# A change to a kernel

A Trainium2 kernel in Tile. Each change is traced through the code before it is run; then its result is given, and at the end why.

## The inputs

From the reference program:

~~~python
D_MODEL = 1024
BATCH = 1
SEQ = 256
DEPTH = 2
D_FF = 4 * D_MODEL
NORM_EPS = 1e-6
N_EVEN = (DEPTH + 1) // 2
N_ODD = DEPTH // 2
GDN_HEADS = 8
GDN_HEAD_DIM = 64
GDN_WIDTH = GDN_HEADS * GDN_HEAD_DIM
GDN_CONV = 4
GDN_CHUNK = 64
SC_WIDTH = D_MODEL - GDN_WIDTH
SC_CONV = 3
EVEN_IN = 4 * GDN_WIDTH + 2 * GDN_HEADS + 3 * SC_WIDTH
NSA_HEADS = 16
NSA_HEAD_DIM = D_MODEL // NSA_HEADS
NSA_KV_GROUPS = 4
NSA_HPG = NSA_HEADS // NSA_KV_GROUPS
NSA_KV_WIDTH = NSA_KV_GROUPS * NSA_HEAD_DIM
CMP_BLOCK = 32
CMP_STRIDE = 16
CMP_HIDDEN = 256
SEL_BLOCK = 64
N_SELECT = 16
WINDOW = 512
Q_BLOCK = 128
ODD_IN = NSA_HEADS * NSA_HEAD_DIM + 6 * NSA_KV_WIDTH + 3 * NSA_HEADS
ROPE_THETA = 500000.0
ROPE_DIM = NSA_HEAD_DIM // 4
kernel_name = 'hybrid_gdn_shortconv_nsa_trunk'
_drawn_inputs = setup_inputs
def setup_inputs(seed: int = 0) -> dict:
    key = jax.random.key(seed)
    ks = jax.random.split(key, 24)
    f32 = jnp.float32
    def nrm(k, shape, scale):
        return jax.random.normal(k, shape, f32) * scale
    def gain(k, shape):
        return 1.0 + 0.01 * jax.random.normal(k, shape, f32)
    dt = jnp.exp(jax.random.uniform(ks[9], (N_EVEN, GDN_HEADS), f32, math.log(1e-3), math.log(0.1)))
    return {
        'x': nrm(ks[0], (BATCH, SEQ, D_MODEL), 1.0),
        'mix_norm': gain(ks[1], (DEPTH, D_MODEL)),
        'mlp_norm': gain(ks[2], (DEPTH, D_MODEL)),
        'w_up': nrm(ks[3], (DEPTH, D_MODEL, D_FF), D_MODEL ** -0.5),
        'w_down': nrm(ks[4], (DEPTH, D_FF, D_MODEL), D_FF ** -0.5),
        'final_norm': gain(ks[5], (D_MODEL,)),
        'ev_w_in': nrm(ks[6], (N_EVEN, D_MODEL, EVEN_IN), D_MODEL ** -0.5),
        'ev_qkv_conv': nrm(ks[7], (N_EVEN, GDN_CONV, 3 * GDN_WIDTH), GDN_CONV ** -0.5),
        'ev_a_log': jnp.log(jax.random.uniform(ks[8], (N_EVEN, GDN_HEADS), f32, 1.0, 16.0)),
        'ev_dt_bias': dt + jnp.log(-jnp.expm1(-dt)),
        'ev_o_norm': gain(ks[10], (N_EVEN, GDN_HEAD_DIM)),
        'ev_sc_conv': nrm(ks[11], (N_EVEN, SC_CONV, SC_WIDTH), SC_CONV ** -0.5),
        'ev_w_out': nrm(ks[12], (N_EVEN, GDN_WIDTH + SC_WIDTH, D_MODEL), D_MODEL ** -0.5),
        'od_w_in': nrm(ks[13], (N_ODD, D_MODEL, ODD_IN), D_MODEL ** -0.5),
        'od_cmp_pos': nrm(ks[14], (N_ODD, CMP_BLOCK, NSA_HEAD_DIM), 0.1),
        'od_cmp_k_w1': nrm(ks[15], (N_ODD, CMP_BLOCK * NSA_HEAD_DIM, CMP_HIDDEN), (CMP_BLOCK * NSA_HEAD_DIM) ** -0.5),
        'od_cmp_k_w2': nrm(ks[16], (N_ODD, CMP_HIDDEN, NSA_HEAD_DIM), CMP_HIDDEN ** -0.5),
        'od_cmp_v_w1': nrm(ks[17], (N_ODD, CMP_BLOCK * NSA_HEAD_DIM, CMP_HIDDEN), (CMP_BLOCK * NSA_HEAD_DIM) ** -0.5),
        'od_cmp_v_w2': nrm(ks[18], (N_ODD, CMP_HIDDEN, NSA_HEAD_DIM), CMP_HIDDEN ** -0.5),
        'od_w_out': nrm(ks[19], (N_ODD, NSA_HEADS * NSA_HEAD_DIM, D_MODEL), D_MODEL ** -0.5),
    }
def setup_inputs(seed=0):
    import zlib
    import numpy as np
    out = dict(_drawn_inputs(seed))
    spreads = {}
    factors = {'mix_norm': 11.58,
     'mlp_norm': 155.218,
     'final_norm': 157.98,
     'ev_o_norm': 200.0,
     'od_cmp_pos': 200.0,
     'od_cmp_k_w1': 23.24,
     'od_cmp_k_w2': 23.472,
     'od_w_in': 7.627,
     'od_cmp_v_w1': 8.0,
     'od_cmp_v_w2': 8.0,
     'od_w_out': 7.572}
    for name, (base, spread) in spreads.items():
        noise = np.random.default_rng([zlib.crc32(name.encode()), seed]).standard_normal(out[name].shape)
        drawn = base * np.exp(spread * noise) if base else spread * noise
        out[name] = jnp.asarray(drawn.astype(out[name].dtype))
    for name, factor in factors.items():
        out[name] = (out[name] * factor).astype(out[name].dtype)
    return out
~~~

## The kernel

This version passes the check below. Parts that the changes do not touch are left out, as marked.

~~~python
from contextlib import ExitStack
import numpy as np
import concourse.bass as bass
import concourse.bacc as bacc
import concourse.tile as tile
from concourse import mybir
from concourse.bass_utils import run_bass_kernel_spmd
F32 = mybir.dt.float32
F32R = mybir.dt.float32r
BF16 = mybir.dt.bfloat16
I32 = mybir.dt.int32
AF = mybir.ActivationFunctionType
OP = mybir.AluOpType
AX = mybir.AxisListType
PSUM = bass.MemoryType.PSUM
D = 1024
T = 256
KT = D // 128
# ... lines 19 to 21 left out
CH = 4096
UN = 1024
# ... lines 24 to 26 left out
STORE, GST = (0, 2, 4, 6, 8), (2,)
# ... lines 28 to 34 left out
TICK, BUSY = 10240 / 3, 1500.0
MAIN, SPLIT, SHARE, LIMIT, FLOOR, CAP, SPARE = 9, 0.5, 0.5, 300, -1500.0, 4000.0, 1
ORDER1 = ('kk', 'q0', 'kc', 'vg', 'cmp', 'q1', 'wo')
def _fm(w, ko):
    a = w.reshape(KT, 128, 4, 128)
    a = a.transpose(1, 0, 2, 3) if ko else a.transpose(1, 2, 0, 3)
    return a.reshape(128, CH)
def _plan():
    w = UN, (1,) * 4
    l1 = []
    for k in ORDER1:
        l1 += {'vg': [(560, (1,) * 8)], 'cmp': [(0, (UN,) * 8)], 'wo': [w, w]}.get(k, [w])
    return [(UN // 2, FIRST), (528, (1,) * 8)] + [w] * 7 + [w] * 16 + l1 + [w] * 16
def _layout(i):
    ev = i['ev_w_in'][0]
    od = i['od_w_in'][0]
    chunks = []
    seg = lambda w, a, b: w[:, a:b]
    tok = lambda w: w.reshape(KT, 128, -1).transpose(1, 0, 2).reshape(128, -1)
    first = [_fm(seg(ev, 512, 1024), not TOK_FIRST)]
    first.append(tok(np.concatenate([seg(ev, 1536, 1792), seg(ev, 2048, 2056),
                                      seg(ev, 1792, 2048), seg(ev, 2056, 2064)], axis=1)))
    chunks.extend(first[::-1] if TOK_FIRST else first)
# ... lines 58 to 65 stand in the diff
            chunks.append(_fm(up[:, c * 512:(c + 1) * 512], c == 0))
        d4 = dn.reshape(32, 128, 8, 128).transpose(2, 1, 0, 3)
        for m in range(8):
            chunks.append(d4[m].reshape(128, CH))
    mlp(0)
    part = {'kc': [_fm(seg(od, 1024, 1536), ORDER1[0] == 'kc')]}
    ks, vs, kw, vw = [od[:, a:a + 256] for a in (1536, 1792, 2048, 2304)]
    kk = np.stack([ks.reshape(D, 2, 128), kw.reshape(D, 2, 128)], axis=2)
    part['kk'] = [_fm(kk.reshape(D, 512), ORDER1[0] == 'kk')]
    gl = od[:, 2560:].reshape(D, 4, 4, 3).transpose(0, 3, 2, 1).reshape(D, 48)
    vg = np.concatenate([vs, gl[:, :24], vw, gl[:, 24:]], axis=1)
    part['vg'] = [tok(vg)]
    part['cmp'] = [np.stack([i[n][0].reshape(16, 128, 256) for n in ('od_cmp_k_w1', 'od_cmp_v_w1')], axis=2)
                   .transpose(1, 0, 2, 3).reshape(128, 2 * CH)]
    q = od[:, :1024].reshape(D, 2, 2, 4, 64).transpose(0, 3, 1, 2, 4).reshape(D, 1024)
# ... lines 81 to 87 stand in the diff
    par = {}
    col = lambda v: v.reshape(-1, 128).T
    rep = lambda v: np.broadcast_to(v.reshape(1, -1), (128, v.size))
    par['wn'] = np.concatenate([col(v) for v in (i['mix_norm'][0], i['mlp_norm'][0], i['mix_norm'][1],
                                                 i['mlp_norm'][1], i['final_norm'])], axis=1)
    par['ident'] = np.eye(128)
    par['hsel'] = np.kron(np.eye(2), np.ones((64, 1)))
    par['taps'] = i['ev_qkv_conv'][0].reshape(4, 12, 128).transpose(2, 1, 0).reshape(128, 48)
# ... lines 96 to 101 left out
    par['lvl'] = np.concatenate([((b[:, None] // s) % 2 == 1) & (c[None, :] // s == b[:, None] // s - 1)
                                 for s in (1, 2, 4, 8, 16)], axis=1)
    par['i32'] = b[:, None] == c[None, :]
    par['onorm'] = rep(i['ev_o_norm'][0])
    par['sctap'] = i['ev_sc_conv'][0].reshape(3, 4, 128).transpose(2, 1, 0).reshape(128, 12)
# ... lines 107 to 109 left out
    one, zero = np.ones((48, T)), np.zeros((48, T))
    par['rc'] = np.tile(np.concatenate([cs, cs, one]), (2, 1))
# ... lines 112 to 116 left out
    par['pos'] = i['od_cmp_pos'][0].reshape(16, 2, 64).transpose(1, 2, 0).reshape(128, 16)
    for nm, k in (('w2k', 'od_cmp_k_w2'), ('w2v', 'od_cmp_v_w2')):
        par[nm] = i[k][0].reshape(2, 128, 64).transpose(1, 0, 2).reshape(128, 128)
# ... lines 120 to 122 left out
    for k, v in par.items():
# ... lines 124 to 126 left out
        parts.append(v)
    xt = i['x'][0].reshape(T, KT, 128).transpose(2, 1, 0).reshape(128, KT * T)
    c32 = lambda a: np.ascontiguousarray(a, dtype=np.float32)
    flat = []
    for c, (n, split) in zip(chunks, _plan(), strict=True):
        for per in split:
            k = per * n or per
            flat.append(np.ravel(c[:, :k]))
            c = c[:, k:]
    return c32(np.concatenate(flat)), c32(xt), c32(np.concatenate(parts, axis=1)), off
class Order:
    OUT = {None: 0.0, 'PE': 175.0, 'V': 10.0, 'A': 10.0, 'G': 10.0, 'D': 1200.0}
    IN = {'PE': 43.0, 'V': 23.0, 'A': 23.0, 'G': 68.0, 'D': 60.0}
    OVER = {'PE': 0.0, 'V': 80.0, 'A': 95.0, 'G': 40.0, 'D': 0.0}
    def __init__(self, banks):
        self.free = {k: 1500.0 for k in self.IN}
# ... lines 143 to 149 stand in the diff
        c = self.cur
        if prio is None:
            prio = 1 if c is None or c.prio in (MAIN, SPLIT) else c.prio
        s = Stream(gen, prio, c)
        self.streams.append(s)
        self._next(s, None)
    def flag(self, name):
        self.flags.setdefault(name, self._now())
    def _now(self):
        c = self.cur
        return max(c.hold, c.t + self.OUT[c.last])
    def release(self, bank):
        self.banks.append((self._now(), self.held.pop(id(bank))[0]))
    def give(self, name):
        self.tokens[name].append(self._now())
    def _lag(self, s, eng):
        return 0.0 if eng == s.last else self.OUT[s.last] + self.IN[eng]
    def spend(self, eng, cost, cols=0.0, port=False):
        c = self.cur
        start = max(self.free[eng], c.hold + self.IN[eng], c.t + self._lag(c, eng))
        if eng == 'PE':
            tick = int(start / TICK)
            if self.cols.get(tick - 1, 0.0) < BUSY:
                cost *= 2
            self.cols[tick] = self.cols.get(tick, 0.0) + cols
            gap = min(start - self.free[eng], 3000.0)
            self.debt = min(max(FLOOR, self.debt + SHARE * 2.4 * (cost + gap) - cols), CAP)
        elif eng == 'G':
            start = max(start, self.port[2])
            self.port[:2] = start, start + cost
        elif port:
            if self.port[0] - cost < start < self.port[1]:
                start = self.port[1]
            self.port[2] = start + cost
# ... lines 184 to 189 stand in the diff
    def _next(self, s, value):
        prev, self.cur = self.cur, s
        try:
            s.want = s.gen.send(value)
        except StopIteration:
            self.streams.remove(s)
        self.cur = prev
    def _start(self, s):
        w = s.want
        if isinstance(w, str):
            return max(self.free[w], s.hold + self.IN[w], s.t + self._lag(s, w)), w
        if isinstance(w, dict):
            now = lambda e: max(self.free[e], s.hold + self.IN[e], s.t + self._lag(s, e))
            e = min(w, key=lambda e: now(e) + w[e])
            return now(e), e
        if w[0] == 'flag':
            at = self.flags.get(w[1])
        elif w[0] == 'bank':
            k = self.spare if s.prio == MAIN else 0
            at = sorted(self.banks)[k][0] if len(self.banks) > k else None
        else:
            at = min(self.tokens.setdefault(w[1], [0.0] * w[2]), default=None)
        return None if at is None else max(s.t, s.hold, at), at
    def run(self):
        while self.streams:
            best = None
            for i, s in enumerate(self.streams):
                t, at = self._start(s)
                prio = -1 if s.prio == MAIN and self.debt > self.limit else s.prio
                if t is not None:
                    key = t + (0.0 if isinstance(s.want, tuple) else YIELD[min(int(prio), 2)]), prio, i
                    if best is None or key < best[0]:
                        best = key, s, at
            assert best, [s.want for s in self.streams]
            _, s, at = best
            w, value = s.want, None
            if isinstance(w, (str, dict)):
                value = at
            else:
                s.hold = max(s.hold, at)
                if w[0] == 'bank':
                    slot = min(self.banks)
# ... lines 232 to 237 stand in the diff
class Stream:
    def __init__(self, gen, prio, parent):
        self.gen, self.prio, self.want = gen, prio, None
        self.t, self.last, self.hold = (parent.t, parent.last, parent.hold) if parent else (0.0, None, 0.0)
TABLES = {AF.Exp: ('e',), AF.Ln: ('l',), AF.Silu: ('s',), AF.Tanh: ('e', 's')}
class Timed:
    def __init__(self, order, name, eng):
        self.order, self.name, self.eng = order, name, eng
    def __getattr__(self, op):
        f = getattr(self.eng, op)
        def call(*a, **k):
            r = f(*a, **k)
            self.order.spend(self.name, *self.cost(op, a, k))
# ... lines 251 to 266 left out
    def other(self, op, a, k, aps, size):
# ... lines 268 to 288 left out
        need = TABLES.get(a[2] if op == 'activation' else None)
        swap = 0.0
        if need and self.order.table not in need:
            self.order.table, swap = need[0], 1283.0
        return (swap + (150 if aps[1].space == PSUM else 188) + 0.85 * n + 95 * isinstance(k.get('scale'), bass.AP)
                + 190 * ('accum_out' in k)),
# ... lines 295 to 301 stand in the diff
    with ExitStack() as ctx, tc.manual_schedule():
        _build(ctx, nc, tc, wts, xin, parin, out, off)
def view(bank, *shape):
    v = bank[:, :int(np.prod(shape))]
    names = "abcd"[:len(shape)]
    return v.rearrange("p (%s) -> p %s" % (" ".join(names), " ".join(names)), **dict(zip(names, shape)))
def _build(ctx, nc, tc, wts, xin, parin, out, off):
    e = Ctx()
    order = e.order = Order(8)
    V, A, PE, G = e.eng = [Timed(order, n, x) for n, x in (('V', nc.vector), ('A', nc.scalar), ('PE', nc.tensor),
                                                           ('G', nc.gpsimd))]
    e.nc, e.tc, e.off = nc, tc, off
    spawn, flag, release = order.spawn, order.flag, order.release
    pool = lambda name, bufs=1, **k: ctx.enter_context(tc.tile_pool(name=name, bufs=bufs, **k))
    const = pool("const")
    stage = pool("stage", SB)
    unitp = pool("unit")
    actp = pool("act", 1)
    tmp = e.tmp = pool("tmp", 2)
    psum = pool("ps", space=PSUM)
    order.get_bank = lambda i: psum.tile([128, 512], F32, name=f"b{i}")
    npar = off['rc'][0]
    par = const.tile([128, npar], F32, name="par")
# ... lines 325 to 335 stand in the diff
        b = yield BANK
        for _ in range(WARM):
            yield 'PE'
            PE.matmul(b, w[:, :128], w, start=True, stop=True)
        release(b)
    pieces, units, left, raw, place = [], [], [], [], []
    at = slot = 0
    for n, split in _plan():
        fits = 2 if 0 < n * max(split) <= UN // 2 else 1
        for j in range(len(split)):
            place.append((slot + j // fits, j % fits * (UN // 2)))
        slot = place[-1][0] + 1
        left += [0] * (slot - len(left))
        for per in split:
            if n:
                units += [(len(pieces), u * n, n) for u in range(per)]
            else:
                raw.append(len(pieces))
            left[place[len(pieces)][0]] += per
            pieces.append((at, per * n or per))
            at += 128 * pieces[-1][1]
    staged, made, taken = {}, {}, [0]
    def get(dst, src, k, name):
        yield 'D'
        nc.sync.dma_start(dst, src)
        order.spend('D', k * 512 / 330)
        flag(name)
# ... lines 363 to 366 left out
    def loads():
        cut = off['ident'][0]
        before = {P2: [get(par[:, cut:], parin[:, cut:npar], npar - cut, 'par2')],
                  RT: [get(e.rtab, parin[:, npar:].rearrange("p (a t) -> p a t", a=2), 2 * T, 'rtab')]}
# ... lines 371 to 373 left out
        before[HEAD] = head + before.get(HEAD, [])
        for p, (pos, k) in enumerate(pieces):
            for g in before.get(p, ()):
                yield from g
            slot, o = place[p]
# ... lines 379 to 385 left out
    def splits(first):
        for i in range(first, len(units), 2):
# ... lines 388 to 393 left out
            hi = unitp.tile([128, UN + 64], F32R, name=f"uh{i % UB}", tag=f"uh{i % UB}")[:, 32:32 + UN]
            lo = unitp.tile([128, UN + 64], F32R, name=f"ul{i % UB}")[:, :UN]
# ... lines 396 to 408 left out
        G.dma_start(lo.bitcast(F32), src, accum_op=OP.add)
        order.later(DLAT)
        split_done(i)
    def split_done(i):
        slot = place[units[i][0]][0]
# ... lines 414 to 417 left out
    def unit(keep=1):
        n = taken[0]
        taken[0] += 1
        if n >= keep:
            flag(f'ud{n - keep}')
        yield 'flag', f'u{n}'
        return made[n]
# ... lines 425 to 429 left out
    e.unit, e.unit_done = unit, lambda back: flag(f'ud{taken[0] - back}')
    P = e.P = lambda k: par[:, off[k][0]:off[k][0] + off[k][1]]
# ... lines 432 to 453 left out
    def mm256(acc, hi, lo, xh, xl, first, last):
        PE.matmul(acc, hi, xh, start=first, stop=False)
        PE.matmul(acc, hi, xl, start=False, stop=False)
        PE.matmul(acc, lo, xh, start=False, stop=last)
    e.mm512, e.mm256 = mm512, mm256
    def banks(n):
        r = []
        for _ in range(n):
            b = yield BANK
            r.append(b)
        return r
    e.banks = banks
    def proj_ko(norm, evac, wide=True, prio=None, per=2):
        accs = yield from banks(4)
        def piece(k, m, u):
            at = k % per * 512 + m * 128
            s = slice(at, at + 128)
            hi, lo = u
            if wide:
                mm512(accs[m], hi[:, s], lo[:, s], norm.x[:, k], k == 0, k == KT - 1)
            else:
                mm256(accs[m][:, :T], hi[:, s], lo[:, s], norm.x[:, k, 0], norm.x[:, k, 1], k == 0, k == KT - 1)
# ... lines 476 to 495 left out
    def proj_m(x, n, evac, wide=False):
        for m in range(n):
            hi, lo = yield from unit()
# ... lines 499 to 508 left out
    def proj_tok(norm, half, finish, prio=None):
        accs = yield from banks(4)
        for k in range(KT):
            hi, lo = yield from unit()
# ... lines 513 to 521 left out
    def proj_out(x, ready, nxt):
        accs = yield from banks(4)
        for k in range(KT - 2):
            yield from ready(k)
            hi, lo = yield from unit()
            for m in range(8):
                if m % GO == 0:
                    yield 'PE'
                s = slice(m * 128, m * 128 + 128)
                mm256(view(accs[m // 2], 2, T)[:, m % 2], hi[:, s], lo[:, s], *x(k), k == 0 and m % 2 == 0, False)
        us = []
        for k in (KT - 2, KT - 1):
            yield from ready(k)
            u = yield from unit(1 + len(us))
            us.append(u)
        def evac(m, acc):
            yield 'V'
            V.tensor_add(X[:, m - 1:m + 1], X[:, m - 1:m + 1], view(acc, 2, T))
            release(acc)
            spawn(nxt.ready(m - 1))
            spawn(nxt.ready(m))
        for m in range(8):
            for k in (KT - 2, KT - 1):
                yield 'PE'
                hi, lo = us[k - KT + 2]
                s = slice(m * 128, m * 128 + 128)
                mm256(view(accs[m // 2], 2, T)[:, m % 2], hi[:, s], lo[:, s], *x(k), False, k == KT - 1 and m % 2 == 1)
# ... lines 549 to 554 stand in the diff
        tb = tmp.tile([128, T], F32, name="tb", bufs=3)
        A.activation(tb, acc[:, T:], AF.Copy)
        yield 'V'
        V.tensor_add(dst, acc[:, :T], tb)
        release(acc)
    def hilo(hi, lo, src):
        yield 'A'
        A.activation(hi, src, AF.Copy)
        yield 'V'
        V.tensor_sub(lo, src, hi.bitcast(F32))
    def rsqrt(dst, v, n):
        t = tmp.tile([128, 16], F32, name="rqt", bufs=3)[:, :n]
        V.tensor_scalar(dst.bitcast(I32), v.bitcast(I32), -0.5, float(0x5f3759df), op0=OP.mult, op1=OP.add)
        V.tensor_mul(t, dst, dst)
        V.tensor_mul(t, t, v)
        V.scalar_tensor_tensor(t, t, -10 / 3, t, op0=OP.add, op1=OP.mult)
        V.scalar_tensor_tensor(dst, t, 5.0, dst, op0=OP.add, op1=OP.mult)
        V.tensor_mul(t, dst, dst)
        V.scalar_tensor_tensor(t, t, -27 / 1024, v, op0=OP.mult, op1=OP.mult)
        V.scalar_tensor_tensor(dst, t, 9 / 16, dst, op0=OP.add, op1=OP.mult)
    e.addab, e.hilo, e.rsqrt = addab, hilo, rsqrt
    class Norm:
        def __init__(self, idx, last=False):
            self.idx, self.last = idx, last
# ... lines 579 to 581 left out
        def ready(self, m):
            w = self.w[:, m:m + 1]
            if self.acc is None:
                self.acc = tmp.tile([128, T], F32, name="nacc", bufs=1)
                if not self.last:
                    x = actp.tile([128, KT * 2 * T + 64], F32R, name="x")[:, 16:16 + KT * 2 * T]
                    self.x = x.rearrange("p (k a t) -> p k a t", k=KT, a=2)
            if not self.last:
                pick = yield dict(A=400, V=261 + (XBIAS if self.idx else XB0))
                if pick == 'A':
                    A.activation(self.x[:, m, 0], X[:, m], AF.Copy, scale=w)
                else:
                    V.tensor_scalar(self.x[:, m, 0], X[:, m], w, None, op0=OP.mult)
                yield 'V'
                V.scalar_tensor_tensor(self.x[:, m, 1], X[:, m], w, self.x[:, m, 0].bitcast(F32),
                                       op0=OP.mult, op1=OP.subtract)
                flag(f'n{self.idx}x{m}')
            self.begun += 1
            first = self.begun == 1
            if not first:
                yield 'take', 'sq', 3
            yield 'A'
            self.count += 1
            last = self.count == KT
            sq = self.acc if first else tmp.tile([128, T], F32, name="sq", bufs=3)
            A.activation(sq, X[:, m], AF.Square)
            if first:
                flag(f'n{self.idx}first')
            else:
                yield 'flag', f'n{self.idx}first'
                if last:
                    yield 'flag', f'n{self.idx}sum'
                    spawn(self.finish(sq), 0)
                else:
                    pick = yield dict(V=334) if not self.idx else dict(G=687)
                    (V if pick == 'V' else G).tensor_add(self.acc, self.acc, sq)
                    order.give('sq')
                    self.sums += 1
                    if self.sums == KT - 2:
                        flag(f'n{self.idx}sum')
            if self.last:
                yield 'G'
                G.tensor_mul(X[:, m], X[:, m], w.to_broadcast([128, T]))
                flag(f'xw{m}')
        def finish(self, sq):
            if not self.last:
                yield 'V'
                V.tensor_add(self.acc, self.acc, sq)
                order.give('sq')
            parts = [self.acc, sq] if self.last else [self.acc]
# ... lines 632 to 637 stand in the diff
                              stop=(t == 1 and x is parts[-1]))
            yield 'V'
            ms = tmp.tile([128, 2], F32, name="ms")
            V.tensor_scalar(ms, ss[:, :2], 1.0 / D, EPS, op0=OP.mult, op1=OP.add)
            release(ss)
            self.col = const.tile([128, 2], F32, name="ncol", bufs=2)
            rsqrt(self.col, ms, 2)
# ... lines 645 to 650 stand in the diff
                self.rows = rb[:, :T]
                flag('rows')
            yield 'A'
            self.rbc = const.tile([128, T], F32, name="rbc", bufs=2)
            A.activation(self.rbc, rb[:, :T], AF.Copy)
            if not self.last:
                release(rb)
            flag(f'norm{self.idx}')
    def main():
        n0 = Norm(0)
        def start(m):
            yield 'flag', f'x{m}'
            yield 'flag', 'par'
            yield from n0.ready(m)
        for m in range(KT):
# ... lines 666 to 670 left out
        order.limit, order.spare = 1e9, SPARE1
# ... lines 672 to 674 left out
        n4 = Norm(4, last=True)
        yield from mlp(e, n3, n4)
        def store(i, a, b):
            for m in range(a, b):
                yield 'flag', f'xw{m}'
            eng = 'G' if i in GST else 'V'
# ... lines 681 to 683 left out
            (G if eng == 'G' else V).tensor_mul(X[:, a:b], X[:, a:b], rows[:, None, :].to_broadcast([128, b - a, T]))
# ... lines 685 to 693 left out
def mlp(e, n, nxt):
    tc, tmp, X, order = e.tc, e.tmp, e.X, e.order
    V, A, PE, G = e.eng
    with tc.tile_pool(name="up", bufs=1) as up:
        U = up.tile([128, 32, 2, T], F32R, name="U")
        def evac(base):
            def f(m, acc):
                yield 'take', 'mlp', 3
                yield 'A'
                t = tmp.tile([128, T], F32, name="t", bufs=3)
                A.activation(t, acc[:, :T], AF.Relu)
                order.release(acc)
                u = up.tile([128, T], F32, name="u", bufs=3)
                A.activation(u, t, AF.Square)
                A.activation(U[:, base + m, 0], u, AF.Copy)
                yield 'V'
                V.tensor_sub(U[:, base + m, 1], u, U[:, base + m, 0].bitcast(F32))
                order.flag(f'U{n.idx}.{base + m}')
                order.give('mlp')
            return f
        yield from e.proj_ko(n, evac(0), wide=False)
# ... lines 715 to 732 left out
        for m in range(KT):
            acc = yield BANK
            for k in range(32):
                if k % 8 == 0:
                    hi, lo = yield from e.unit()
# ... lines 738 to 743 left out
def layer0(e, n, nxt):
    nc, tc, tmp, X, P, ident, order = e.nc, e.tc, e.tmp, e.X, e.P, e.ident, e.order
    V, A, PE, G = e.eng
    rsqrt, hilo, banks = e.rsqrt, e.hilo, e.banks
    spawn, flag, release, give = order.spawn, order.flag, order.release, order.give
    with ExitStack() as ctx:
        p1 = ctx.enter_context(tc.tile_pool(name="g1", bufs=1))
        p2 = ctx.enter_context(tc.tile_pool(name="g2", bufs=2))
        m4 = ctx.enter_context(tc.tile_pool(name="m4", bufs=1))
# ... lines 753 to 873 left out
        def conv_evac(m0, dst, done, pool=(), twice=False):
            left = [4]
            def evac(m, acc):
                yield 'flag', 'norm0'
                kind = 'pool' if m in pool else 'conv'
                yield 'take', kind, 2
                yield 'V'
                pre = padded(kind)
                V.tensor_mul(pre[:, 4:], acc[:, :T], n.rbc)
                release(acc)
                yield 'take', 'cv' + kind, CVB[kind]
                c = p2.tile([128, T], F32, name="cv" + kind, bufs=CVB[kind])
                w = taps[:, m0 + m]
                if m in pool:
                    yield from pool_conv(c, pre, w, 4)
                else:
                    pick = yield TAP
                    if pick == 'A':
                        A.activation(c, pre[:, 4:], AF.Copy, scale=w[:, 3:4])
                    else:
                        V.tensor_scalar(c, pre[:, 4:], w[:, 3:4], None, op0=OP.mult)
                    for j in range(3):
                        yield 'V'
                        V.scalar_tensor_tensor(c, pre[:, 1 + j:1 + j + T], w[:, j:j + 1], c, op0=OP.mult, op1=OP.add)
                give(kind)
                if twice:
                    yield 'A'
                    A.activation(dst[:, m], c, AF.Tanh, scale=0.5)
                    yield 'V'
                    V.scalar_tensor_tensor(dst[:, m], dst[:, m], 1.0, c, op0=OP.add, op1=OP.mult)
                else:
                    yield 'flag', 'E1'
                    if GZ:
                        yield 'flag', 'eg'
                    yield 'A'
                    A.activation(dst[:, m], c, AF.Silu)
                give('cv' + kind)
                left[0] -= 1
                if not left[0]:
                    flag(done)
# ... lines 914 to 969 left out
        def invert(c):
# ... lines 971 to 984 left out
            def step(shift, mask=None):
                yb = yield BANK
# ... lines 987 to 1047 left out
        def solve(c, rhs):
            x = big(f"x{c}")
            lb, hb = yield from banks(2)
            lo, hi = view(lb, 8, 64), view(hb, 8, 64)
# ... lines 1052 to 1058 left out
            yb = yield BANK
# ... lines 1060 to 1129 left out
        ya = []
        def output(c):
# ... lines 1132 to 1161 left out
            ss = tmp.tile([128, 8], F32, name="oss")
# ... lines 1163 to 1172 left out
            if c == 0:
                p1.tile([128, 40], F32, name="gap1")
                ya.extend(p1.tile([128, 4, T], F32R, name=f"ya{a}", tag=("kb", "yl")[a]) for a in range(2))
# ... lines 1176 to 1180 left out
        yb = []
        sc = {}
        def cg_evac(m, acc):
            if m == 0:
# ... lines 1185 to 1187 left out
                sc['cg'] = p1.tile([128, 4, T], F32, name="CG", tag="vf")
                sc['r2'] = tmp.tile([128, T], F32, name="r2", bufs=1)
# ... lines 1190 to 1209 left out
        def bg_evac(m, acc):
# ... lines 1211 to 1213 left out
            if not yb:
                yb.extend(m4.tile([128, 4, T], F32R, name=f"yb{a}") for a in range(2))
            yield 'V'
            t = p2.tile([128, T], F32, name="bgt", tag="lsq")
            V.tensor_mul(t, acc[:, :T], sc['cg'][:, m])
            release(acc)
            yield from hilo(yb[0][:, m], yb[1][:, m], t)
            give('bg')
            flag(f'yb{m}')
# ... lines 1223 to 1237 left out
        yield from e.proj_m(n.x, 4, bg_evac)
        def ready(k):
            if k < 4:
                yield 'flag', f'yb{k}'
# ... lines 1242 to 1248 stand in the diff
    hilo, banks = e.hilo, e.banks
    spawn, flag, release, give = order.spawn, order.flag, order.release, order.give
    with ExitStack() as ctx:
        p1 = ctx.enter_context(tc.tile_pool(name="a1", bufs=1))
        p2 = ctx.enter_context(tc.tile_pool(name="a2", bufs=2))
        small = lambda nm, *sh: p1.tile([128, *sh], F32, name=nm)
        KC = p1.tile([128, 2, 4, 128], F32, name="kc", tag="px1_4")
        rtab, rope = e.rtab, small("rope", 2, T)
        rs8, hcol = small("rs8", 2), small("hcol", 2)
        swap = [(i + 8) % 16 if i < 16 else i for i in range(32)]
        KD = p1.tile([128, 2, 2, 2, T], F32R, name="KD")
        KL = p1.tile([128, 2, 2, T], F32R, name="KL")
        VT, gate = small("VT", 2, 2, 256), small("gate", 2, 48)
        gates = gate.rearrange("p t (b i g) -> p t b i g", b=3, i=4)
        KCB = small("KCB", 2, 2, 16)
        VCB = [small(f"VCB{p}", 128) for p in range(2)]
        VCB2 = [[p1.tile([128, 128], F32R, name=f"vcb{p}{a}") for a in range(2)] if CL else VCB[p] for p in range(2)]
        hv = small("hv", 2, 4, 32)
        ohl = [None] * 4
        pcs = [small(f"pc{b}", 2, 4, 32) for b in range(2)]
        cneg = P('cneg').rearrange("p (t n) -> p t n", t=2)
        valid = P('valid').rearrange("p (t n) -> p t n", t=2)
        def clear():
            yield 'G'
            for t in (*VCB, *pcs, KCB, hv):
                G.memset(t, 0.0)
            flag('cleared')
        def scales():
            yield 'flag', 'norm2'
            yield 'V'
            for t, f in ((rs8, 0.125), (hcol, 0.5)):
                V.tensor_scalar(t, n.col, f, None, op0=OP.mult)
            flag('scales')
            yield 'G'
# ... lines 1283 to 1285 left out
            V.tensor_scalar(rtab, rope, 0.125, None, op0=OP.mult)
            flag('ropeq')
        def copy(dst, src, eng):
            n = int(np.prod(src.shape[1:]))
            ps = src.space == PSUM
            pick = yield dict(A=(52 if ps else 95) + 0.83 * n, V=68 + (1.04 if ps else 0.52) * n) if PK else eng
# ... lines 1292 to 1308 left out
        p1.tile([128, 16], F32, name="gap1")
# ... lines 1310 to 1321 left out
        def ks_evac(m, acc):
# ... lines 1323 to 1336 left out
            own = [slice(64 * s, 64 * s + 64) for s in range(2)]
            for s in range(2):
                yield from copy(KD[own[s], s, m // 2, m % 2], t[own[s]], 'A')
            for s in range(2):
                yield from copy(KD[own[1 - s], s, m // 2, m % 2], t[own[s]], 'V')
            yield 'V'
            for s in range(2):
                V.tensor_sub(KL[own[s], m // 2, m % 2], t[own[s]], KD[own[s], s, m // 2, m % 2].bitcast(F32))
            give('ks')
            flag(f'ks{m}')
        def v_evac(accs):
            yield 'flag', 'scales'
            for t in range(2):
                for b in range(2):
                    yield 'A'
                    a = accs[2 * t + b]
# ... lines 1353 to 1356 left out
            V.tensor_scalar(gate, gate, 0.5, 0.5, op0=OP.mult, op1=OP.add)
            flag('VT')
        def compress():
            for i in range(2):
                yield 'flag', f'blocks{i}'
            hb = yield BANK
# ... lines 1363 to 1373 left out
        def compressed(hb):
# ... lines 1375 to 1381 left out
            tb = yield BANK
# ... lines 1383 to 1421 left out
        def attend(i, p, QQ, use):
            u = 2 * i + p
            yield 'take', f'slot{u % SLOTS}', 1
# ... lines 1425 to 1431 left out
            (V if pick == 'V' else G).tensor_mul(r, QQ[:, p], rtab[:, 0])
# ... lines 1433 to 1437 left out
            yield 'take', 'qr', 3
            qr = p2.tile([128, 2, T], F32R, name="qr", bufs=3)
            own = [slice(64 * s, 64 * s + 64) for s in range(2)]
            for s in range(2):
                yield from copy(qr[own[s], s], r[own[s]], 'A')
            yield 'V'
            for s in range(2):
                V.tensor_sub(qr[own[1 - s], s], r[own[s]], qr[own[s], s].bitcast(F32))
            give('rope')
            nm, den = (p2.tile([128, 2, 2, 2], F32, name=k, bufs=SLOTS) for k in ("nm", "den"))
            PX = [p1.tile([128, 2, 2, 128 * (t + 1)], F32, name=f"px{t}_{u % SLOTS}") for t in range(2)]
            for b in range(2):
# ... lines 1450 to 1469 stand in the diff
        def soften(u, s, t, bank, sc, PX, nm, den):
            yield 'V'
            V.tensor_reduce(nm[:, t, s], sc, axis=AX.X, op=OP.max, negate=True)
            for b in range(2):
                yield 'A'
                A.activation(PX[t][:, s, b], sc[:, b], AF.Exp, bias=nm[:, t, s, b:b + 1],
# ... lines 1476 to 1481 stand in the diff
                for s in range(2):
                    yield 'flag', f'px{u}.{s}{t}'
            yield 'flag', 'VT'
            yield 'V'
            V.reciprocal(den, den)
            V.tensor_mul(den, den, gates[:, :, 1:3, i, 2 * p:2 * p + 2].rearrange("p t b g -> p t g b"))
            for b in range(2):
                for s in range(2):
                    for t in range(2):
                        x, w, n = PX[t][:, s, b], den[:, t, s, b:b + 1], 128 * (t + 1)
                        pick = yield dict(V=128 + 0.52 * n, A=145 + 0.83 * n, G=160 + 2.09 * n) if PW else 'V' if t else 'G'
                        if pick == 'V':
                            V.tensor_scalar(x, x, w, None, op0=OP.mult)
# ... lines 1495 to 1500 left out
        def compare(i, QQ, use):
            yield 'flag', 'cmp0'
            yield 'take', 'compare', 2
            cb = yield BANK
            cs = view(cb, 2, 2, 32)
# ... lines 1506 to 1534 left out
            pb = yield BANK
            pt = view(pb, 2, 128)
# ... lines 1537 to 1550 left out
        def combine(i, p, PX):
            u = 2 * i + p
            yield 'flag', f'pw{u}.0'
            ob = yield BANK
            O = ob[:, :T]
            turns, spreads = [4], [2]
            for b in range(2):
                yield 'flag', f'pw{u}.{b}'
                tss = [None, None]
                for s in range(2):
                    spawn(turn(u, b, s, PX, tss, turns))
                spawn(spread(i, p, b, tss, O, spreads))
            yield 'flag', f'pv{u}'
            yield 'flag', 'cmp1'
            yield 'flag', f'pct{i}'
            yield 'PE'
            pct, left = pcts[i]
            if CL:
                x = pct.rearrange("p a t q -> p a (t q)")
                e.mm256(O, *VCB2[p], x[:, 0], x[:, 1], False, True)
# ... lines 1571 to 1575 left out
            if ohl[i] is None:
                ohl[i] = p1.tile([128, 2, 2, T], F32R, name=f"ohl{i}", tag=f"ohl{i}")
            yield from hilo(ohl[i][:, 0, p], ohl[i][:, 1, p], O)
            release(ob)
            flag(f'o{u}')
        def turn(u, b, s, PX, tss, left):
            tb = yield BANK
# ... lines 1583 to 1588 stand in the diff
            left[0] -= 1
            if not left[0]:
                give(f'slot{u % SLOTS}')
            ts = p2.tile([128, 384], F32, name="pts", tag="pts", bufs=PTS)
            yield from copy(ts, tp, 'V' if s else 'A')
            release(tb)
            tss[s] = ts
            flag(f'ts{u}.{b}{s}')
        def spread(i, p, b, tss, O, left):
# ... lines 1598 to 1600 left out
            for s in range(2):
                g = 2 * p + s
                PE.matmul(O[64 * s:64 * s + 64], VT[:, 0, b, g * 64:g * 64 + 64], tss[s][:, :256],
                          start=left[0] == 2, stop=False)
            for s in range(2):
                g = 2 * p + s
                PE.matmul(O[64 * s:64 * s + 64, 128:], VT[:, 1, b, g * 64:g * 64 + 64], tss[s][:, 256:],
# ... lines 1608 to 1612 left out
        cur = {}
        def q_evac(base):
            def f(m, acc):
                i, p = divmod(base + m, 2)
                if p == 0:
                    yield 'take', 'QQ', 3
                    cur[i] = p2.tile([128, 2, T], F32, name="QQ", bufs=3), [3], [2]
# ... lines 1620 to 1635 left out
        for k in ORDER1:
            if k in ('kc', 'kk'):
                evac, wide = (kc_evac, False) if k == 'kc' else (ks_evac, False)
                if k == ORDER1[0]:
                    yield from e.proj_ko(n, evac, wide=wide)
                else:
                    yield from e.proj_m(n.x, 4, evac, wide=wide)
            elif k == 'vg':
                yield from e.proj_tok(n, 280, v_evac)
            elif k == 'cmp':
                yield from compress()
            elif k in ('q0', 'q1'):
# ... lines 1648 to 1654 stand in the diff
    nc = bacc.Bacc("TRN2", target_bir_lowering=False, num_devices=1)
    arrays, aps = {}, []
    for name, a in (("wts", wts), ("xt", xt), ("par", par)):
        arrays[name] = a
        aps.append(nc.dram_tensor(name, a.shape, mybir.dt.from_np(a.dtype), kind="ExternalInput").ap())
    out = nc.dram_tensor("out_0_dram", (128, KT, T), F32, kind="ExternalOutput").ap()
# ... lines 1661 to 1664 left out
    return np.ascontiguousarray(o.transpose(2, 1, 0).reshape(1, T, D))
~~~

## The check

Each version is built for the chip and then run in the instruction-level simulator with its race detector on. The run must end, and the outputs must be finite and agree with the reference within bounds. A version can fail by a data race, a semaphore race, a deadlock, NaN or inf, wrong values, a read of memory that it has not written, or a refusal by the build. The simulator fills memory that was never written with NaN and refuses most reads of bytes that still belong to an earlier tile. Tile gives a tile its slot at its first write; tiles of one tag take their slots in the order in which the code first writes them, while other ready work may be reordered; a deadlock over slots is found when the kernel is built. The race detector takes semaphore waits and drains, with what follows from them, as order. Queue order serves between TensorE's matmuls and transposes, except in the row-tile case below; on another engine it does not order a compute instruction's write after an earlier compute instruction's read, whatever the distance. It also counts as data races, when nothing orders them, two engines on one PSUM bank and 32-partition quadrant, reads included; two matmuls from different row tiles of one tiling mode into one bank and quadrant; and two Pool instructions in which different Q7 cores both read or both write the same 16 partitions, the cores being counted from each operand's start partition. A wait on an engine's compute instruction covers its earlier compute instructions. Most reads of SBUF or PSUM bytes last written under another tensor's name are refused, padding included.

## Change 1, to the kernel above

~~~diff
--- before.py
+++ after.py
@@ -58,8 +58,11 @@
     for c in (1024, 0, 2576, 3088, 2064):
         chunks.append(_fm(seg(ev, c, c + 512), False))
     eo = i['ev_w_out'][0].reshape(2, 4, 128, 1024)
-    for h in (1, 0):
-        chunks.append(eo[h].transpose(1, 0, 2).reshape(128, CH))
+    if HALF[0]:
+        a = eo[::-1].reshape(8, 128, 2, 512).transpose(2, 1, 0, 3)
+        chunks.extend(a.reshape(2, 128, CH))
+    else:
+        chunks.extend(eo[h].transpose(1, 0, 2).reshape(128, CH) for h in (1, 0))
     def mlp(l):
         up, dn = i['w_up'][l], i['w_down'][l]
         for c in range(8):
@@ -81,7 +84,8 @@
     for c in range(2):
         part[f'q{c}'] = [_fm(q[:, c * 512:(c + 1) * 512], False)]
     wo = i['od_w_out'][0].reshape(2, 2, 4, 64, 1024).transpose(2, 0, 1, 3, 4).reshape(1024, 1024)
-    part['wo'] = [h.transpose(1, 0, 2).reshape(128, CH) for h in wo.reshape(2, 4, 128, 1024)]
+    part['wo'] = [h.transpose(1, 0, 2).reshape(128, CH) for h in
+                  (wo.reshape(8, 128, 2, 512).transpose(2, 0, 1, 3) if HALF[1] else wo.reshape(2, 4, 128, 1024))]
     for k in ORDER1:
         chunks.extend(part[k])
     mlp(1)
@@ -143,7 +147,7 @@
         self.port = [0.0, 0.0, 0.0]
         self.streams, self.cur, self.flags = [], None, {}
         self.banks = [(0.0, i) for i in range(banks)]
-        self.get_bank, self.held, self.spare = None, {}, SPARE
+        self.get_bank, self.held, self.since, self.spare = None, {}, {}, SPARE
         self.tokens, self.table = {}, 'e'
         self.cols, self.debt, self.limit = {}, 0.0, LIMIT
     def spawn(self, gen, prio=None):
@@ -184,6 +188,10 @@
         c.t = start + cost
         self.free[eng] = c.t - self.OVER[eng]
         c.last = eng
+    def idle(self, eng, bank):
+        c = self.cur
+        start = max(c.hold + self.IN[eng], c.t + self._lag(c, eng))
+        return start - max(self.free[eng], self.since[id(bank)] + self.IN[eng])
     def later(self, ns):
         self.cur.t += ns
         self.cur.last = None
@@ -232,6 +240,7 @@
                     self.banks.remove(slot)
                     value = self.get_bank(slot[1])
                     self.held[id(value)] = slot[1], value
+                    self.since[id(value)] = slot[0]
                 elif w[0] == 'take':
                     self.tokens[w[1]].remove(min(self.tokens[w[1]]))
             self._next(s, value)
@@ -295,7 +304,8 @@
 BANK = ('bank',)
 UB, SB, SPARE1 = 4, 8, 0
 SLOTS, PTS = 4, 4
-WARM = 9
+WARM, KEEP, KMAX = 11, 900.0, 8
+ONE, WO, HALF = 1, 0, (0, 1)
 class Ctx:
     pass
 def build(nc, tc, wts, xin, parin, out, off):
@@ -325,11 +335,21 @@
     X = e.X = const.tile([128, KT, T], F32, name="X")
     e.rtab = const.tile([128, 2, T], F32, name="rtab")
     ones = const.tile([128, 1], F32, name="ones")
+    e.zeros = const.tile([128, 512], BF16, name="zeros")
+    def keep(bank):
+        gap = order.idle('PE', bank)
+        if gap > KEEP:
+            n = min(int((gap - 400) / 215), KMAX)
+            for _ in range(n):
+                nc.tensor.matmul(bank, e.zeros[:, :128], e.zeros, start=True, stop=True)
+            at = int(order.free['PE'] / TICK)
+            order.cols[at] = order.cols.get(at, 0.0) + n * 512
+    e.keep = keep
     def begin():
         yield 'V'
         V.memset(ones, 1.0)
         tmp.tile([128, 72], F32, name="gap", bufs=1)
-        w = unitp.tile([128, 2 * UN + 128], BF16, name="warm", tag=f"uh{UB - 1}")[:, :512]
+        w = e.zeros
         V.memset(w, 0.0)
         yield 'A'
         A.activation(tmp.tile([128, 1], F32, name="tb", bufs=3), ones, AF.Copy)
@@ -549,6 +569,37 @@
             if m % 2:
                 spawn(evac(m, accs[m // 2]))
         e.unit_done(2)
+    def proj_half(x, ready, nxt):
+        def evac(m, acc):
+            yield 'V'
+            V.tensor_add(X[:, m - 1:m + 1], X[:, m - 1:m + 1], view(acc, 2, T))
+            release(acc)
+            spawn(nxt.ready(m - 1))
+            spawn(nxt.ready(m))
+        for half in range(2):
+            accs = yield from banks(2)
+            def piece(k, m, u):
+                at = k % 2 * 512 + m * 128
+                hi, lo = (a[:, at:at + 128] for a in u)
+                mm256(view(accs[m // 2], 2, T)[:, m % 2], hi, lo, *x(k), k == 0 and m % 2 == 0, k == KT - 1 and m % 2 == 1)
+            for k in range(KT - 2):
+                yield from ready(k)
+                if k % 2 == 0:
+                    u = yield from unit()
+                for m in range(4):
+                    yield 'PE'
+                    piece(k, m, u)
+            for k in (KT - 2, KT - 1):
+                yield from ready(k)
+            u = yield from unit()
+            for m in range(4):
+                for k in (KT - 2, KT - 1):
+                    yield 'PE'
+                    piece(k, m, u)
+                if m % 2:
+                    spawn(evac(4 * half + m, accs[m // 2]))
+        e.unit_done(1)
+    e.proj_half = proj_half
     e.proj_ko, e.proj_m, e.proj_tok, e.proj_out = proj_ko, proj_m, proj_tok, proj_out
     def addab(acc, dst):
         yield 'A'
@@ -632,6 +683,8 @@
             yield 'flag', 'par2'
             ss = yield BANK
             yield 'PE'
+            if self.last:
+                keep(ss)
             for i, x in enumerate(parts):
                 for t in range(2):
                     PE.matmul(ss[:, t:t + 1], x[:, t * 128:t * 128 + 128], ones, start=(t == 0 and i == 0),
@@ -645,6 +698,8 @@
             flag(f'col{self.idx}')
             rb = yield BANK
             yield 'PE'
+            if self.last:
+                keep(rb)
             for t in range(2):
                 PE.transpose(rb[:, t * 128:t * 128 + 128], self.col[:, t:t + 1].to_broadcast([128, 128]), ident)
             if self.last:
@@ -1242,7 +1297,7 @@
             else:
                 yield 'flag', 'ya0'
                 yield 'flag', 'ya1'
-        yield from e.proj_out(lambda k: [y[:, k % 4] for y in (yb if k < 4 else ya)], ready, nxt)
+        yield from (e.proj_half if HALF[0] else e.proj_out)(lambda k: [y[:, k % 4] for y in (yb if k < 4 else ya)], ready, nxt)
 def layer1(e, n, nxt):
     nc, tc, tmp, X, P, ident, order = e.nc, e.tc, e.tmp, e.X, e.P, e.ident, e.order
     V, A, PE, G = e.eng
@@ -1450,20 +1505,29 @@
                 yield 'flag', f'ks{2 * p + b}'
             for t in range(2):
                 n = 128 * (t + 1)
-                bk = yield from banks(2)
-                sc = [view(b, 2, n) for b in bk]
+                one = ONE and not t
+                if one:
+                    b = yield BANK
+                    bk, sc = [b, b], [view(b, 2, 2, n)[:, s] for s in range(2)]
+                else:
+                    bk = yield from banks(2)
+                    sc = [view(b, 2, n) for b in bk]
                 q = slice(t * 128, t * 128 + 128)
                 yield 'PE'
+                e.keep(bk[0])
                 for s in range(2):
-                    PE.matmul(sc[s], qr[:, s, q], KD[:, s, p, :, :n], start=True, stop=False)
+                    PE.matmul(sc[s], qr[:, s, q], KD[:, s, p, :, :n], start=not (one and s), stop=False)
                 yield 'PE'
                 for s in range(2):
                     PE.matmul(sc[s], qr[own[s], s, q], KL[own[s], p, :, :n], start=False, stop=False)
                 yield 'PE'
                 for s in range(2):
                     PE.matmul(sc[s][:, :, n - 128:], e.identb, e.ngeb[:, None, :].to_broadcast([128, 2, 128]),
-                              start=False, stop=True)
-                    spawn(soften(u, s, t, bk[s], sc[s], PX, nm, den))
+                              start=False, stop=not one or s == 1)
+                    if not one:
+                        spawn(soften(u, s, t, bk[s], sc[s], PX, nm, den))
+                if one:
+                    spawn(soften2(u, bk[0], PX, nm, den))
             give('qr')
             spawn(weigh(i, p, PX, den))
             spawn(combine(i, p, PX))
@@ -1476,6 +1540,17 @@
                              accum_out=den[:, t, s, b:b + 1])
             release(bank)
             flag(f'px{u}.{s}{t}')
+        def soften2(u, bank, PX, nm, den):
+            sc = view(bank, 2, 2, 128)
+            yield 'V'
+            V.tensor_reduce(nm[:, 0], sc, axis=AX.X, op=OP.max, negate=True)
+            for s in range(2):
+                for b in range(2):
+                    yield 'A'
+                    A.activation(PX[0][:, s, b], sc[:, s, b], AF.Exp, bias=nm[:, 0, s, b:b + 1],
+                                 accum_out=den[:, 0, s, b:b + 1])
+                flag(f'px{u}.{s}0')
+            release(bank)
         def weigh(i, p, PX, den):
             u = 2 * i + p
             for t in range(2):
@@ -1583,6 +1658,7 @@
             tp = tb[:, :384]
             yield 'take', 'pts', PTS
             yield 'PE'
+            e.keep(tb)
             PE.transpose(tp[:, :128], PX[0][:, s, b], ident)
             PE.transpose(tp[:, 128:256], PX[1][:, s, b, :128], ident)
             PE.transpose(tp[:, 256:], PX[1][:, s, b, 128:], ident)
@@ -1648,7 +1724,8 @@
                 yield from e.proj_m(n.x, 4, q_evac(4 * int(k[1])))
         def ready(k):
             yield 'flag', f'o{k}'
-        yield from e.proj_out(lambda k: [ohl[k // 2][:, a, k % 2] for a in range(2)], ready, nxt)
+        yield 'flag', f'o{WO}'
+        yield from (e.proj_half if HALF[1] else e.proj_out)(lambda k: [ohl[k // 2][:, a, k % 2] for a in range(2)], ready, nxt)
 def kernel(**inputs):
     i = {k: np.asarray(v) for k, v in inputs.items()}
     wts, xt, par, off = _layout(i)
~~~

### Trace

1. Hunks in order.
- `_layout`, layer 0: a `HALF[0]` branch; with `HALF = (0, 1)` the else branch yields the same two chunks, h = 1, 0.
- `_layout`, `wo`: with `HALF[1] = 1` the two chunks become column halves, indexed (half, k, p, 512).
- `Order`: `since`, `idle`; host bookkeeping only.
- Constants: `WARM` 11, `KEEP` 900, `KMAX` 8, `ONE` 1, `WO` 0.
- New `const` tile `zeros` [128, 512] bf16; `keep(bank)` issues full-bank matmuls of zeros; the warm-up reads `e.zeros` in place of the tile of tag `uh3`.
- New `proj_half`: two banks per half, units consumed one per two k.
- `keep(ss)`, `keep(rb)` in the last norm.
- Layer 0 call: still `proj_out`.
- `attend`: for t = 0 both s share one bank; flags change; `keep(bk[0])`; `soften2` replaces two `soften`.
- `turn`: `keep(tb)`.
- Layer 1 end: wait on flag `o0`, then `proj_half`.

2. Layout of `wo` against `proj_half`. `wo.reshape(8, 128, 2, 512).transpose(2, 0, 1, 3)` gives h of shape (k 8, p 128, 512); `h.transpose(1, 0, 2).reshape(128, CH)` gives column k·512 + c. `_plan` still gives `[w, w]`, eight units of 1024, so unit j of a half holds k = 2j, 2j+1. `at = k % 2 * 512 + m * 128`: k = 0, m = 0 gives 0; k = 3, m = 2 gives 768; k = 7, m = 3 gives 896, ending at 1024. Units taken per half: k = 0, 2, 4, and one for k = 6, 7, four in all, eight over both halves, matching the plan. The `evac` index is `4 * half + m` = 1, 3, 5, 7, covering `X[:, 0:2]` up to `X[:, 6:8]`, and output chunk 4·half + m equals columns half·512 + m·128. Indices agree. `unit()` flags `ud{n-1}` on each take and `e.unit_done(1)` flags the last, so no unit is left unreleased.

3. Accumulation in `proj_half`. Does the second region of a bank add onto stale data? `first` is `k == 0 and m % 2 == 0`: m = 0 starts bank 0 at columns 0:256 over all four quadrants. The Trainium skill, "PSUM — Partial Sum Buffer", states that such a start clears the written-bits of the whole bank on the quadrants written, and that a later group on disjoint columns then overwrites. So m = 1, columns 256:512, overwrites at k = 0 and adds afterwards. `last` falls on k = 7, m odd, and `evac` is spawned after it, so the read follows the bank's final write in trace order.

4. `zeros` and `keep`. The first writer is `V.memset(w, 0.0)` with `w = e.zeros`, under the name `zeros`, all 512 columns, in `begin`; the `keep` calls come in layer 1 and the last norm, later in trace order, and Tile orders the read after that write. Growth is 1 KiB per partition; the total cannot be formed because pool contents are left out. Operands are bf16 in SBUF, K = 128, M = 128, N = 512, output one fp32 bank: legal. Removing the `warm` tile removes one user of tag `uh3` and only the write-after-read wait the next `uh3` unit had on it.

5. `keep` and the written-bits. After `keep` all bits are set and data is zero. For `ss`: the first matmul has `start=(t == 0 and i == 0)`, which clears the bank; column 1 then overwrites, and i = 1 adds. For `bk[0]`: s = 0 has `start=True`. For `rb` and `tb`: transposes follow, landing on zeros, so adding or overwriting gives the same value. `since[id(value)]` is set on every bank grant, and `keep` is always passed the granted object. These matmuls are full-row, and they take over the wait on the bank's previous reader. No value changes.

6. Flags in the shared bank, t = 0, n = 128. `view(b, 2, 2, 128)[:, s]`: s = 0 is columns 0:256, s = 1 is 256:512, both on partitions 0–127. First loop: s = 0 `start=True`; s = 1 `start=not (1 and 1)` = False, finds bits clear and overwrites. Second and third loops add. `stop` is set only at s = 1 of the third loop. Read in sequence, the arithmetic is right.

7. Row tiles in the second loop. The line is `PE.matmul(sc[s], qr[own[s], s, q], KL[own[s], p, :, :n], start=False, stop=False)`, with `own = [slice(64 * s, 64 * s + 64) ...]`. For s = 0 both operands start at partition 0 with K = 64; for s = 1 both start at partition 64 with K = 64. The Trainium skill, "TensorE: Matmul & The Clock Gate", states that the row tile position follows the operands' start partition, and that matmuls in distinct row groups run concurrently. The two are therefore row tiles 0 and 64 of one 64-row mode. Each has M = 128 (`q` spans 128 columns), so each writes all four quadrants. Before the change `sc[0]` and `sc[1]` lay in two banks from `banks(2)`. Now `bk = [b, b]`, so both write bank b, every quadrant, issued back to back in one `for s` loop after one `yield 'PE'`.

Does anything order them? Both are TensorE instructions with no other engine's access between them; they only read SBUF operands already complete, and Tile gives two TensorE instructions on one bank queue order only, so no semaphore wait comes between them. The `yield` only steers the host ordering. No drain or wait is printed between them. Queue order does not serve across row tiles under the check's rule, and the PSUM page says different row tiles cannot share a bank at once, and that the measured result is a collision error. The suspicion stands: this occurs at u = 0, t = 0, and again in all eight `attend` calls. For t = 1, `one` is False and two banks remain.

8. `soften2`. `nm[:, 0]` is [128, 2, 2], matching the reduction of `view(bank, 2, 2, 128)` over X, all 512 columns written in step 6. The activations take `nm` as bias, so ScalarE reads the bank after the VectorE reduce. Flags `px{u}.00` and `px{u}.10` are both raised, which `weigh` awaits, and `release(bank)` runs once for one grant. It is spawned after the last matmul, so no reader meets a TensorE write.

9. `yield 'flag', 'o0'` waits on a flag raised by `combine` for u = 0, without holding banks; `proj_half` holds two banks where `proj_out` held four, so bank pressure falls and no cycle is added.

10. Weighing. Layout, flags, `zeros` and `keep` close on printed lines. The only unformed item is the SBUF total with 1 KiB added, which would be a build refusal but is only possible. The fault of step 7 is certain on every schedule: two K = 64 matmuls from row tiles 0 and 64 into one bank and quadrant with only queue order. The forecast is a data race, reported at the first `attend` with t = 0.

Verdict before the run: it fails with a data race (chance of passing: 7 in 100).

### Result

The version failed with a data race.

~~~text
PsumBankConflict: PSUM bank conflict (core 0): PE WRITE(b2_5513) and the earlier PE WRITE(b2_5513) both use PSUM bank 2, partitions 0-31, and nothing orders them: the earlier instruction is PE instruction #3531 and engine PE is only synchronized with PE instructions through #3504. PSUM collision: two Tensor Engine matmuls from different row tiles (stationary operands at SBUF partitions 0 and 64, tiling mode 64x128) write the same PSUM bank quadrant (partitions 0-127 and 0-127) without ordering. The PE array runs different row tiles of one tiling mode concurrently; on trn2 this is NRT error 1004 (PSUM_COLLISION) at 4 or more fp32 columns per matmul and silently wrong sums at 1-2 columns.
Prior Instruction I-5519 :  PE Matmult out=[dt.float32@b2_5513_set:[[512, 128], [1, 256]]] in=[dt.float32r@KL_4968_set:[[1024, 64], [256, 2], [1, 128]], dt.float32r@qr_5345_set:[[512, 64], [1, 128]]] start_tensor_calc=False stop_tensor_calc=False tile_size=(64, 128) tile_position=(0, 0) 
Current Instruction I-5520 :  PE Matmult out=[dt.float32@b2_5513_set+256:[[512, 128], [1, 256]]] in=[dt.float32r@KL_4968_set+65536:[[1024, 64], [256, 2], [1, 128]], dt.float32r@qr_5345_set+33024:[[512, 64], [1, 128]]] start_tensor_calc=False stop_tensor_calc=False tile_size=(64, 128) tile_position=(64, 0) 
~~~

## Trying a fix

Step 7 already found this fault. The message's I-5519 and I-5520 are its two KL matmuls, row tiles 0 and 64, at b2_5513 and b2_5513+256; #3531 is the earlier, beyond the #3504 through which PE is synchronized. The repair tried here puts a semaphore path between them.

~~~diff
--- before.py
+++ after.py
@@ -1520,4 +1520,8 @@
                 yield 'PE'
                 for s in range(2):
+                    if one and s:
+                        yield 'V'
+                        V.tensor_scalar(qr[:, :, :1], qr[:, :, :1].bitcast(F32), 1.0, None, op0=OP.mult)
+                        yield 'PE'
                     PE.matmul(sc[s], qr[own[s], s, q], KL[own[s], p, :, :n], start=False, stop=False)
                 yield 'PE'
~~~

The VectorE write of column 0 of qr overlaps what the s = 0 matmul reads, so it waits for that matmul; the s = 1 matmul reads column 0 and waits for VectorE. That orders the row tiles with one bank kept and no space added. Multiplying already rounded values by 1.0 changes nothing. The main risks are refusal of the in-place form and a later fault that the first one hid, in proj_half or keep; both look modest. Chance of passing: 80 in 100.

The patched version passed the check.

The run confirms that the VectorE write between the two `KL` matmuls orders them, and that the whole program's values pass the check; it was not run on a chip. The patch cures the fault: `V.tensor_scalar` must wait for the s = 0 matmul, which reads column 0 of `qr`, and the s = 1 matmul must wait for it. It gives up the overlap of the two row tiles at t = 0 and adds one VectorE instruction there.

## Why change 1 failed

The rule, stated alike by the message and the Trainium skill, "PSUM — Partial Sum Buffer": different row tiles of one tiling mode may not write one bank and quadrant unsynchronised. The same line stands in the earlier kernel, where `banks(2)` gave each s its own bank; `bk, sc = [b, b], ...` removed that protection.

A chip would be harmed: that page reports error 1004 from 4 fp32 columns per matmul, and these write 256 (not run on a chip).

The trace in hindsight. Step 7 decided it, by the real cause. Step 9 is false in "`proj_half` holds two banks": the second `banks(2)` follows `spawn(evac(...))`, and only `evac` releases, so up to four can be out at once. Step 7's "all eight `attend` calls" and step 9's "without holding banks" rested on left-out lines. The kernel built and ran, which settles the SBUF doubt of steps 4 and 10. The first run stopped at the race; the patched version ran to the end and its outputs agreed with the reference, which bears out the indices and accumulation of steps 2 and 3.

To carry over. When a change merges two PSUM accumulators into one bank, list every matmul that writes it with its operands' start partition and depth. Two from different row tiles of one tiling mode, as the 64-row matmuls at partitions 0 and 64 are here, on the same quadrants, need separate banks, a wait or an explicit drain between them, or operands on one row tile, as full 128-row operands are.
